# A change to a kernel

A Trainium2 kernel in raw Bass. Each change is traced through the code before it is run; then its result is given, and at the end why.

## The inputs

From the reference program:

~~~python
D_MODEL = 1024
BATCH = 1
SEQ = 128
DEPTH = 2
DEC_BATCH = 1
DEC_SEQ = 512
PAST_LEN = 128
GRID_W = 64
HEAD_DIM = 64
N_HEADS_A = 8
N_KV_A = 2
N_HEADS_B = 8
N_KV_B = 2
A_WIDTH = N_HEADS_A * HEAD_DIM
B_WIDTH = N_HEADS_B * HEAD_DIM
KV_WIDTH_A = N_KV_A * HEAD_DIM
KV_WIDTH_B = N_KV_B * HEAD_DIM
C_WIDTH = 512
C_GROUPS = 4
C_GROUP_DIM = C_WIDTH // C_GROUPS
CHUNK = 128
BLOCK = 128
WINDOW = 128
N_BRANCH = 3
IN_WIDTH = 2 * A_WIDTH + 2 * KV_WIDTH_A + 2 * B_WIDTH + 2 * KV_WIDTH_B + 3 * C_WIDTH
ROPE_BASE = 10000.0
ROPE_FREQS = HEAD_DIM // 4
EPS = 1e-6
NEG_INF = -1e30
DEEPNORM_ALPHA = (2 * DEPTH) ** 0.25
DEEPNORM_BETA = (8 * DEPTH) ** -0.25
kernel_name = 'hybrid_flow_prefix_trunk_step'
_drawn_inputs = setup_inputs
def setup_inputs(seed: int = 0) -> dict:
    key = jax.random.key(seed)
    ks = jax.random.split(key, 32)
    nrm = lambda k, shape, s: jax.random.normal(k, shape, jnp.float32) * s
    D = D_MODEL
    cache_shape = (DEC_BATCH, DEPTH, PAST_LEN, N_KV_A, HEAD_DIM)
    return {
        'x_prompt': nrm(ks[0], (BATCH, SEQ, D), 1.0),
        'x_sample': nrm(ks[1], (DEC_BATCH, DEC_SEQ, D), 1.0),
        'cache_a_k': nrm(ks[2], cache_shape, 1.0),
        'cache_a_v': nrm(ks[3], cache_shape, 1.0),
        'cache_b_k': nrm(ks[4], (DEC_BATCH, DEPTH, PAST_LEN, N_KV_B, HEAD_DIM), 1.0),
        'cache_b_v': nrm(ks[5], (DEC_BATCH, DEPTH, PAST_LEN, N_KV_B, HEAD_DIM), 1.0),
        'c': nrm(ks[6], (DEC_BATCH, D), 1.0),
        'c_ctx': nrm(ks[7], (D,), 1.0),
        'w_mod': nrm(ks[8], (DEPTH, D, 3 * D), D ** -0.5),
        'b_mod': nrm(ks[9], (DEPTH, 3 * D), 0.02),
        'w_in': nrm(ks[10], (DEPTH, D, IN_WIDTH), D ** -0.5),
        'q_norm': 1.0 + nrm(ks[11], (DEPTH, HEAD_DIM), 0.02),
        'k_norm': 1.0 + nrm(ks[12], (DEPTH, HEAD_DIM), 0.02),
        'sink': nrm(ks[13], (DEPTH, N_HEADS_B), 0.5),
        'sgu_g': 1.0 + nrm(ks[14], (DEPTH, C_WIDTH), 0.02),
        'sgu_b': nrm(ks[15], (DEPTH, C_WIDTH), 0.02),
        'w_spatial': nrm(ks[16], (DEPTH, C_GROUPS, CHUNK, CHUNK), CHUNK ** -0.5),
        'b_spatial': nrm(ks[17], (DEPTH, C_GROUPS, CHUNK), 0.02),
        'w_proj_a': nrm(ks[18], (DEPTH, A_WIDTH, D), A_WIDTH ** -0.5 * DEEPNORM_BETA),
        'w_proj_b': nrm(ks[19], (DEPTH, B_WIDTH, D), B_WIDTH ** -0.5 * DEEPNORM_BETA),
        'w_proj_c': nrm(ks[20], (DEPTH, C_WIDTH, D), C_WIDTH ** -0.5 * DEEPNORM_BETA),
        'w_gate': nrm(ks[21], (DEPTH, D, N_BRANCH * D), D ** -0.5),
        'b_gate': nrm(ks[22], (DEPTH, N_BRANCH * D), 0.02),
        'w_out': nrm(ks[23], (DEPTH, D, D), D ** -0.5 * DEEPNORM_BETA),
        'ln_g': 1.0 + nrm(ks[24], (DEPTH, D), 0.02),
        'ln_b': nrm(ks[25], (DEPTH, D), 0.02),
    }
def setup_inputs(seed=0):
    import zlib
    import numpy as np
    out = dict(_drawn_inputs(seed))
    spreads = {}
    factors = {'cache_a_k': 8.0,
     'cache_a_v': 8.0,
     'cache_b_k': 8.0,
     'cache_b_v': 8.0,
     'q_norm': 8.0,
     'k_norm': 9.53,
     'sink': 59.109,
     'sgu_g': 24.467,
     'sgu_b': 24.123,
     'b_spatial': 23.631,
     'b_gate': 8.0}
    for name, (base, spread) in spreads.items():
        noise = np.random.default_rng([zlib.crc32(name.encode()), seed]).standard_normal(out[name].shape)
        drawn = base * np.exp(spread * noise) if base else spread * noise
        out[name] = __import__('jax').numpy.asarray(drawn.astype(out[name].dtype))
    for name, factor in factors.items():
        out[name] = (out[name] * factor).astype(out[name].dtype)
    return out
~~~

## The kernel

This version passes the check below. Parts that the changes do not touch are left out, as marked.

~~~python
from contextlib import ExitStack
import numpy as np
import concourse.bass as bass
from concourse import mybir
P = 128
F32 = mybir.dt.float32
F32R = mybir.dt.float32r
ALU = mybir.AluOpType
ACT = mybir.ActivationFunctionType
AX = mybir.AxisListType
D = 1024
DEPTH = 2
T = 5
LAT = T - 1
TOK = T * P
HALF = TOK // 2
HALF_D = D // 2
HD = 64
NKV = 2
GRP = 4
HEADS = NKV * GRP
KT_D = D // P
BW = 512
KT_B = BW // P
COLS = 256
UK = 4
RAW = 3
RING = 4
EPS = 1e-6
ALPHA = (2 * DEPTH) ** 0.25
NEG = -1e30
CACHE = T
SINK_ROW = 96
UNIT = 1024
BANKS = 8
IN_COLS = {"q_a": 0, "kv_a": 512, "g_a": 768, "q_b": 1280, "kv_b": 1792, "g_b": 2048, "u_c": 2560, "v_c": 3072, "g_c": 3584}
WIDTH = {"q_a": 512, "kv_a": 256, "q_b": 512, "kv_b": 256, "v_c": 512, "out0": 512, "out1": 512}
FIRST_MODS = (0, 4, 1, 5, 2, 6, 3, 7)
def key_slots(br, tile):
    if tile == 0:
        return [(0, None)]
    if br == "a":
        return [(s, None) for s in (1, 2, 3, 4, CACHE)]
    band = [(s, {-1: "before", 0: None, 1: "after"}[s - tile]) for s in (tile - 1, tile, tile + 1) if 1 <= s < T]
    return band + [(CACHE, None)]
def step_slots(br, g):
    if g >= HEADS:
        return [(0, 0, 0)]
    if br == "a":
        return [(s, 1, 4) for s in (CACHE, 1, 2, 3, 4)]
    return [(CACHE, 1, 4)] + [(s, max(1, s - 1), min(4, s + 1)) for s in (1, 2, 3, 4)]
def score_units(br, g):
    if g >= HEADS:
        return ["heads"]
    return [0, 1, 2, 3, "cache"] if br == "a" else [0, 1, 2, 3]
def chunks(stage, n):
    return [("cr", stage[1], stage, i, n) for i in range(n)]
def whole(stage):
    return chunks(stage, 1) + [stage]
SEQUENCE = (0, 1, 2, 3, 8, 4, 5, 6, 7, 9)
def attention(l, br, filler, lag):
    steps = [(g, i) for g in SEQUENCE for i in range(len(step_slots(br, g)))]
    units = {g: [("S", l, br, g, u) for u in range(len(score_units(br, g)))] for g in SEQUENCE}
    out = [*units[0], *units[1], ("row", l, br, 0)]
    filler = list(filler)
    per_step = -(-len(filler) // len(steps)) if filler else 0
    later = []
    def product(n):
        g, i = steps[n]
        out.append(("PV", l, br, g, i))
        if i == len(step_slots(br, g)) - 1:
            out.append(("O", l, br, g))
            if br == "b" and g != SEQUENCE[-1]:
                out.append(("es", l, br, SEQUENCE[SEQUENCE.index(g) + 1]))
            if g >= HEADS or g % 2:
                later.append([2, ("og", l, br, g)])
                later.append([4, ("ol", l, br, g)])
    def tick():
        for item in later:
            item[0] -= 1
        while later and later[0][0] <= 0:
            out.append(later.pop(0)[1])
    for n, (g, i) in enumerate(steps):
        at, count = SEQUENCE.index(g), len(step_slots(br, g))
        out.append(("ST", l, br, g, i))
        if br == "b" and n == 0:
            out.append(("es", l, br, g))
        if i == 0 and at + 1 < len(SEQUENCE):
            out.append(("row", l, br, SEQUENCE[at + 1]))
        if at + 2 < len(SEQUENCE):
            ahead = units[SEQUENCE[at + 2]]
            out.extend(ahead[len(ahead) * i // count:len(ahead) * (i + 1) // count])
        if n >= lag:
            product(n - lag)
        tick()
        out.extend(filler[:per_step])
        del filler[:per_step]
    for n in range(len(steps) - lag, len(steps)):
        product(n)
        tick()
    out.extend(event for _, event in later)
    return out + filler
def spread(main, extra):
    out, n = [], 0
    for i, e in enumerate(main):
        out.append(e)
        want = len(extra) * (i + 1) // len(main)
        out.extend(extra[n:want])
        n = want
    return out
def layer_order(l):
# ... lines 112 to 120 left out
    def mm(name):
        return [("mm", l, name, n) for n in range(KT_D * WIDTH[name] // UNIT)]
    def gate(br, c):
        return ("gT", l, br, c)
    def ins(name):
        return [("in", l, name, t) for t in range(T)]
    out.extend(mm("kv_a"))
    kv = ins("kv_a")
    out.extend(chunks(gate("a", 0), 2)[:1] + kv[0:1] + chunks(gate("a", 0), 2)[1:] + [gate("a", 0)] + kv[1:2])
    q = mm("q_a")
    out.extend([q[0], kv[2], ("kt", l, "a", 0), q[1], ("kt", l, "a", 1), kv[3], q[2], ("kt", l, "a", 2), kv[4], q[3],
                ("kt", l, "a", 3)])
    qs = ins("q_a")
    out.extend([qs[1], *whole(gate("a", 1)), ("kt", l, "a", 4), ("kt", l, "a", CACHE), qs[2], *whole(gate("a", 2)),
                ("qt", l, "a", 1), qs[3], *whole(gate("a", 3)), ("qt", l, "a", 2), qs[4], *whole(("z", l, 0, 0)),
                ("qt", l, "a", 3), qs[0], *whole(("z", l, 0, 1)), ("qt", l, "a", 4), ("qt", l, "a", 0)])
    out.append(("pool", 6, 7))
    filler = []
    for j in range(2, KT_D):
        filler.extend(chunks(("z", l, 0, j), 7))
        filler[-1] = (filler[-1], ("z", l, 0, j))
    out.extend(flat(attention(l, "a", filler, 3)))
    out.append(("pool", 0, 1, 2, 3, 4, 5, 6, 7))
    out.extend(mm("kv_b"))
    kv = ins("kv_b")
    out.extend(("sg", l, j) for j in range(2))
    out.extend([*kv[0:2], *whole(("y", l, 0, 0)), kv[2], *whole(("y", l, 0, 1))])
    out.extend(("sg", l, j) for j in range(2, KT_D))
    q = mm("q_b")
    out.extend([q[0], ("kt", l, "b", 0), ("kt", l, "b", 1), kv[3], q[1], ("kt", l, "b", 2), kv[4], q[2],
                ("kt", l, "b", 3), q[3]])
    qs = ins("q_b")
    out.extend([qs[1], *whole(("y", l, 0, 2)), ("kt", l, "b", 4), ("kt", l, "b", CACHE), qs[2], *whole(("y", l, 0, 3)),
                ("qt", l, "b", 1), qs[3], *whole(("y", l, 0, 4)), ("qt", l, "b", 2), qs[4], *whole(("y", l, 0, 5)),
                ("qt", l, "b", 3), qs[0], *whole(("y", l, 0, 6)), ("qt", l, "b", 4), *whole(("y", l, 0, 7)),
                ("qt", l, "b", 0)])
    for c in range(KT_B):
        out.extend(whole(gate("b", c)))
    out.extend(attention(l, "b", [], 3))
    out.append(("load", l, "late"))
    def gates(r):
        for j in range(0, KT_D, 2):
            mods = {0: [], 1: []}
            if r == 2:
                mods[0] = [("mod", l, 8 + j // 2)]
            if r == 1 and l + 1 < DEPTH:
                mods = {i: [("mod", l + 1, FIRST_MODS[j + i])] for i in range(2)}
            out.extend(whole(("z", l, r, j)))
            out.extend((*m, 0) for m in mods[0])
            if r == 2 and j == 2:
                out.append(("load", l, "x"))
            if r == 2 and j == 6:
                out.extend(whole(("z", l, r, j + 1)))
                out.extend((*m, 1) for m in mods[0])
                out.extend(whole(("y", l, r, j)))
                out.extend(("m", l, i) for i in range(j - 1))
                out.extend(whole(("y", l, r, j + 1)))
            else:
                out.extend(whole(("y", l, r, j)))
                out.extend((*m, 1) for m in mods[0])
                out.extend(whole(("z", l, r, j + 1)))
                out.extend((*m, 0) for m in mods[1])
                out.extend(whole(("y", l, r, j + 1)))
                out.extend((*m, 1) for m in mods[1])
            if r == 2:
                out.append(("bc", l, j // 2))
            out.extend(("col", *m[1:]) for i in range(2) for m in mods[i] if r == 1)
    gates(1)
    out.extend(mm("v_c"))
    vs = ins("v_c")
    for c in range(KT_B):
        out.extend(vs[c:c + 1])
        out.extend(whole(gate("c", c)))
    out.extend([vs[4], ("vn", l)])
    for c in range(KT_B):
        out.extend(whole(gate("u", c)))
    out.extend(("mix", l, g) for g in range(KT_B))
    gates(2)
    if l + 1 < DEPTH:
        out.append(("load", l + 1, "pack"))
    out.extend(("m", l, j) for j in range(KT_D - 3, KT_D))
    out.extend(mm("out0"))
    out.extend(("out", l, half, t) for half in range(2) for t in range(T))
    out.append(("end", l))
    return out
def flat(events):
    for e in events:
        if isinstance(e[0], tuple):
            yield from e
        else:
            yield e
def weight_units(order):
    units, users, freed = [], {}, []
    def add(what, event):
        units.append(what)
        freed.append(event)
        return len(units) - 1
# ... lines 218 to 231 left out
    return units, users, freed
def with_splits(order, freed, lag):
    count, out, started = len(freed), [], False
    due = {n: lag for n in range(RING)}
    turn = 0
# ... lines 237 to 251 left out
    units, users, freed = weight_units(order)
# ... lines 253 to 266 left out
ORDER, LOADS, SPLIT_LOAD, MOD_LOAD, USERS, FREED = complete_order()
def bank_plan():
    place, former, count, holder = {}, {}, [0] * BANKS, [None] * BANKS
    taken, busy = [-1] * BANKS, {}
    free_for_all = set(range(BANKS))
    now, turn = 0, {"S": 0, "ST": 0, "O": 0}
    def take(stage, banks, first=None, until=None):
        if first is None:
            options = [b for b in range(BANKS - banks + 1)
                       if all(b + i in free_for_all and b + i not in busy.values() for i in range(banks))]
            assert options, (stage, busy, now)
            first = min(options, key=lambda b: max(taken[b:b + banks]))
        mine = range(first, first + banks)
        assert not any(b in busy.values() for b in mine), (stage, busy)
        if until is not None:
            for i, b in enumerate(mine):
                busy[(until, i)] = b
        place[stage] = (first, count[first])
        count[first] += 1
        former[stage] = sorted({holder[b] for b in mine} - {None}, key=str)
        for b in mine:
            holder[b] = stage
            taken[b] = now
    for e in ORDER:
        now += 1
        kind = e[0]
        for key in [k for k in busy if k[0] == e]:
            taken[busy.pop(key)] = now
        if kind == "pool":
            free_for_all = set(e[1:])
        elif kind == "mod" and e[3] == 0:
            take(e[:3], 1, until=(*e[:3], 1))
        elif kind in ("col", "bc", "kt", "qt"):
            take(e, 1)
        elif kind in ("h", "mix"):
            take(e, 2)
        elif kind == "cr" and e[3] == 0:
            take(e[2], 2, until=e[2])
        elif kind == "mm" and e[3] == 0:
            for t in range(T):
                stage = ("out", e[1], 0, t) if e[2] == "out0" else ("in", e[1], e[2], t)
                take(stage, 1, until=stage)
        elif kind == "out" and e[2] == 1:
            take(e, 1)
        elif kind in ("S", "row"):
            take(e, 1, turn["S"] % 2)
            turn["S"] += 1
        elif kind == "ST":
            take(e, 1, 2 + turn["ST"] % 2)
            turn["ST"] += 1
        elif kind == "PV" and e[4] == 0:
            stage = ("O",) + e[1:4]
            take(stage, 1, 4 + turn["O"] % 2, until=stage)
            turn["O"] += 1
    return place, former
PLACE, FORMER = bank_plan()
def numbers():
    index, seen = {}, {}
    for e in ORDER:
        kind = e[0]
# ... lines 327 to 336 left out
        index[e] = seen.get(group, 0)
        seen[group] = index[e] + 1
    return index
NO = numbers()
USED_NO = {}
for _e in [e for e in ORDER if e[0] == "mm" and e[3] < KT_D * WIDTH[e[2]] // UNIT - 1]:
    USED_NO[_e] = len(USED_NO) + 1
STAGED_BEFORE_SQ = {}
# ... lines 345 to 350 left out
STEPS = [e for e in ORDER if e[0] == "ST"]
LAST_O = {e[1:3]: e for e in ORDER if e[0] == "O"}
PV_NO = {}
for _e in [e for e in ORDER if e[0] == "PV" and e[4] < len(step_slots(*e[2:4])) - 1]:
    PV_NO[_e] = len(PV_NO) + 1
def k_buffer(t):
    return 0 if t == 0 else 1 + (t - 1) % 2
# ... lines 358 to 377 left out
V_HI, O_DONE, OG_OF, MOD_USER = counts()
ROWS = [e for e in ORDER if e[0] == "row"]
OGS = [e for e in ORDER if e[0] == "og"]
O_STAGES = [e for e in ORDER if e[0] == "O"]
Y_SUMS = [e for e in ORDER if e[0] == "y" and e[2] > 0]
MODS = [e[:3] for e in ORDER if e[0] == "mod" and e[3] == 0]
ES = [e for e in ORDER if e[0] == "es"]
MIXES = [e for e in ORDER if e[0] == "mix"]
PACK = {"b_gate": 3 * KT_D, "norm": 2 * 2 * HD, "sink": HEADS, "cache_k": 2 * NKV * 2 * HD, "cache_v": 2 * P,
        "w_sp": KT_B * P, "b_sp": KT_B * P}
PACK_AT = {}
# ... lines 389 to 392 left out
PACK_SIZE = _at
CONST_SIZE = P + 2 * P + 2 * P + LAT * 2 * HD + 2 * KT_D + DEPTH * 2 * KT_D
def build(nc, a, outs):
    with ExitStack() as ctx:
        def sb(name, shape, dt=F32):
            return ctx.enter_context(nc.sbuf_tensor(name, shape, dt))
        def sem(name):
            return ctx.enter_context(nc.semaphore(name))
# ... lines 401 to 420 left out
        def part(name):
            return pack[:, PACK_AT[name]:PACK_AT[name] + PACK[name]]
# ... lines 423 to 436 left out
        rqk = sb("rqk", [P, 2, HEADS])
        top = sb("top", [P, 3, 2, GRP])
        one_row = sb("one_row", [P, 3, HD], F32R)
        at0 = (nc.sbuf_base + 63) // 64 * 64
        X0, M0, O0, A0 = 0, 20480, 40960, 61440
        ARENA = 53248
        sb("phase_memory", [P, (A0 + ARENA + 64) // 4])
        def at(name, offset, shape, dt=F32):
            size = int(np.prod(shape[1:])) * 4
            assert offset + size <= A0 + ARENA, name
            return nc.alloc_sbuf_tensor_at(name, shape, dt, offset=at0 + offset)
        x = at("x", X0, [P, T, D])
        p_f = at("p_f", X0, [P, 3, BW])
        p_hi = at("p_hi", X0 + 6144, [P, 3, BW], F32R)
        q_m = at("q_m", X0 + 12288, [P, 2, BW], F32R)
        o_inv = at("o_inv", X0 + 16384, [P, BW])
        square = at("square", X0, [P, 2, BW])
        rot_c = at("rot_c", X0 + 4096, [P, BW])
        rot_s = at("rot_s", X0 + 6144, [P, BW])
        q_st = at("q_st", X0 + 8192, [P, 3, BW])
        vn = at("vn", X0, [P, T, BW])
        xn = at("xn", M0, [P, T, D])
        merge = at("merge", M0, [P, KT_D, TOK])
        m_lo = at("m_lo", M0, [P, KT_D, TOK], F32R)
        o_hi = at("o_hi", O0, [P, KT_B, TOK], F32R)
        o_lo = at("o_lo", O0 + 10240, [P, KT_B, TOK], F32R)
        g_t = at("g_t", O0 + 10240, [P, KT_B, TOK])
        hf = at("hf", A0, [P, 2, TOK])
        q_t = at("q_t", A0, [P, HEADS, TOK], F32R)
        k_hi = at("k_hi", A0 + 20480, [P, NKV, TOK + P], F32R)
        k_lo = at("k_lo", A0 + 26624, [P, NKV, TOK + P], F32R)
        vv = at("vv", A0 + 32768, [P, T + 1, 2, 3, HD], F32R)
        p_lo = at("p_lo", A0 + 41984, [P, 3, BW], F32R)
        o_sum = at("o_sum", A0 + 48128, [P, 2, BW])
        sink_row = slice(SINK_ROW, SINK_ROW + 1)
        es, es_hi, es_lo = o_inv[sink_row, :], q_m[sink_row, 0, :], q_m[sink_row, 1, :]
        sgu_g = at("sgu_g", A0, [P, BW])
        sgu_b = at("sgu_b", A0 + 2048, [P, BW])
        c_out = at("c_out", A0 + 4096, [P, 2, TOK])
        m_hi = at("m_hi", A0, [P, KT_D, TOK], F32R)
        gate_bc = at("gate_bc", A0 + 20480, [P, 2, D])
        ln_g_bc = at("ln_g_bc", A0 + 28672, [P, D])
        ln_b_bc = at("ln_b_bc", A0 + 32768, [P, D])
        b_modg_bc = at("b_modg_bc", A0 + 36864, [P, D])
        scaled = at("scaled", A0 + 36864, [P, 2, BW])
        sg = at("sg", A0 + 40960, [P, 2, TOK])
        gy = at("gy", A0 + 46080, [P, 2, TOK])
        x_mid = nc.dram_tensor("x_mid", (T * P, D), F32).ap()
        ps = ctx.enter_context(nc.psum_tensor("ps", [P, BANKS, 512], F32))
        def slot(b, banks=2):
            return ps[:, b:b + banks, :].rearrange("p b n -> p (b n)")
        x_loaded, const_loaded = sem("x_loaded"), sem("const_loaded")
# ... lines 489 to 495 left out
        drained = [sem(f"drained{i}") for i in range(BANKS)]
# ... lines 497 to 501 left out
        es_hi_made, es_lo_made, ones_ready, pv_done = (sem(n) for n in ("es_hi_made", "es_lo_made", "ones_ready", "pv_done"))
# ... lines 503 to 508 left out
        class Tally:
            def __init__(self, step):
                self.step, self.n = step, {}
            def did(self, instruction, semaphore=None):
                s = semaphore or self.step
                instruction.then_inc(s, 1)
                self.n[s.name] = self.n.get(s.name, 0) + 1
                return s, self.n[s.name]
        def wait_filled(eng, stage):
            s, k = PLACE[stage]
            eng.wait_ge(filled[s], k + 1)
            return s
        def wait_drained(eng, stage):
            s, k = PLACE[stage]
            eng.wait_ge(drained[s], k + 1)
        def raw_at(n):
            return n % RAW, 16 * (n // RAW + 1)
        def head_rows(g):
            return slice(HD * (g % 2), HD * (g % 2) + HD)
        def og_part(tile, g):
            return tile[:, g // 2, P:TOK] if g < HEADS else tile[:, 2 * (g - HEADS):2 * (g - HEADS) + 2, 0:P]
        def og_sum(n, g):
            return o_sum[:, n % 2, :] if g < HEADS else o_sum[:, n % 2, 0:2 * P].rearrange("p (c n) -> p c n", c=2)
        def v_blocks(slot_key, kv):
            two = slice(kv, kv + 2)
            return tuple(vv[:, slot_key, n, two, :].rearrange("p s d -> p (s d)") for n in range(2))
        def o_rows(kv):
            return slice(HD * kv, HD * kv + HD)
        with nc.Block() as block:
            @block.sync
            def _(sp):
                splits = 0
                for n in range(len(LOADS)):
                    r, _ = raw_at(n)
                    if n >= RAW:
                        before = LOADS[n - RAW]
                        if before[0] == "mod":
                            if before[3] == 0:
                                sp.wait_ge(mod_half, MODS.index(before[:3]) + 1)
                            else:
                                wait_filled(sp, before[:3])
                        else:
                            splits += 1
# ... lines 552 to 554 left out
                for t in range(T):
                    sp.wait_ge(x_done, T * last + t + 1)
                    dst = outs["y_prompt"][0] if t == 0 else outs["y_sample"][0, (t - 1) * P:t * P, :]
                    sp.dma_start(dst, x[:, t, :]).then_inc(final, 16)
                sp.wait_ge(final, 16 * T)
            @block.tensor
            def _(pe):
                tally = Tally(None)
                did = tally.did
                def begin(stage):
                    for f in FORMER[stage]:
                        wait_drained(pe, f)
                    return PLACE[stage][0]
                def split_product(out, st_hi, st_lo, mv_hi, mv_lo, start, stop):
                    pe.matmul(out, st_hi, mv_hi, start=start, stop=False)
                    pe.matmul(out, st_hi, mv_lo, start=False, stop=False)
                    return pe.matmul(out, st_lo, mv_hi, start=False, stop=stop)
                def tile_product(stage, u, k_first, width, acts, ready):
                    t, b = stage[3], PLACE[stage][0]
                    hi, lo = acts
                    for k in range(UNIT // width):
                        kk = k_first + k
                        if ready is not None:
                            pe.wait_ge(ready, stage[1] * KT_D + kk + 1)
                        cols, tok = slice(k * width, (k + 1) * width), slice(t * P, (t + 1) * P)
                        last = split_product(ps[:, b, 0:width], hi[:, kk, tok], lo[:, kk, tok],
                                             w_hi[:, u % RING, cols], w_lo[:, u % RING, cols], kk == 0, kk == KT_D - 1)
                    return last
# ... lines 583 to 621 left out
                for e in ORDER:
# ... lines 623 to 726 left out
                    elif kind == "ST":
# ... lines 728 to 730 left out
                        s = begin(e)
                        n = NO[("row",) + e[1:4]]
                        if i == 0:
                            wait_drained(pe, ("row",) + e[1:4])
                        key = slice(slot_key * P, (slot_key + 1) * P)
                        if g < HEADS:
                            cols = slice((t0 - 1) * P, t1 * P)
                            q = q_t[:, g, t0 * P:(t1 + 1) * P]
                            masks = [(t, m) for t in range(t0, t1 + 1) for k, m in key_slots(br, t) if k == slot_key and m]
                        else:
                            cols = slice(0, BW)
                            q = q_t[:, kv * GRP:(kv + 1) * GRP, 0:P]
                            masks = []
                        pe.matmul(ps[:, s, cols], k_hi[:, kv, key], q, start=True, stop=False)
                        last = pe.matmul(ps[:, s, cols], k_lo[0:HD + 1, kv, key], q_m[0:HD + 1, n % 2, cols],
                                         start=False, stop=not masks)
                        for t, m in masks:
                            last = pe.matmul(ps[:, s, (t - 1) * P:t * P], ident_r[:, :], mask_r[:, 1 if m == "before" else 0, :],
                                             start=False, stop=(t, m) == masks[-1])
                        did(last, filled[s])
                    elif kind == "PV":
                        _, l, br, g, i = e
                        step = ("ST",) + e[1:]
                        ends = i == len(step_slots(br, g)) - 1
                        slot_key, t0, t1 = step_slots(br, g)[i]
                        kv = g // GRP if g < HEADS else g - HEADS
                        stage = ("O", l, br, g)
                        b = begin(stage) if i == 0 else PLACE[stage][0]
                        cols = slice((t0 - 1) * P, t1 * P) if g < HEADS else slice(0, BW)
                        n = NO[step]
                        high, low = v_blocks(slot_key, kv)
                        pe.wait_ge(p_hi_made, n + 1)
                        pe.matmul(ps[:, b, cols], high, p_hi[:, n % 3, cols], start=i == 0, stop=False)
                        pe.matmul(ps[:, b, cols], low, p_hi[:, n % 3, cols], start=False, stop=False)
                        pe.wait_ge(p_lo_made, n + 1)
                        last = pe.matmul(ps[:, b, cols], high, p_lo[:, n % 3, cols], start=False, stop=ends and br == "a")
                        if ends and br == "b":
                            n = NO[("es", l, br, g)]
                            pe.wait_ge(es_lo_made, n + 1)
                            one = one_row[SINK_ROW:SINK_ROW + 1, kv:kv + 2, :].rearrange("p s d -> p (s d)")
                            pe.matmul(ps[:, b, :], one, es_hi, start=False, stop=False)
                            last = pe.matmul(ps[:, b, :], one, es_lo, start=False, stop=True)
                        did(last, filled[b] if ends else pv_done)
                    elif kind == "mix":
                        _, l, g = e
                        s = begin(e)
                        pe.wait_ge(vn_ready, T * (l + 1))
                        for t in range(T):
                            last = pe.matmul(slot(s)[:, t * P:(t + 1) * P], vn[:, t, g * P:(g + 1) * P], w_sp_t[:, g, :],
                                             start=True, stop=True)
                        did(last, filled[s])
                    elif kind == "out" and e[2] == 1:
                        begin(e)
                        for n, u in enumerate(USERS[("out1", e[1])]):
                            if e[3] == 0:
                                pe.wait_ge(w_ready, u + 1)
# ... lines 787 to 789 left out
            def _(act):
                tally = Tally(act_step)
                did = tally.did
                def load(sm, dst, src):
                    act.dma_start(dst, src).then_inc(sm, 16)
                load(const_loaded, consts[:, :], a["consts"])
                for t in range(T):
# ... lines 797 to 802 left out
                def split_hi(n):
                    r, full = raw_at(SPLIT_LOAD[n])
                    act.wait_ge(raw_full[r], full)
                    if n >= RING:
                        free = FREED[n - RING]
                        if free in USED_NO:
                            act.wait_ge(w_used, USED_NO[free])
                        elif free[0] == "mm":
                            wait_filled(act, ("out", free[1], 0, T - 1) if free[2] == "out0" else ("in", *free[1:3], T - 1))
                        else:
                            wait_filled(act, free)
                    did(act.activation(w_hi[:, n % RING, :], raw[:, r, :], ACT.Copy), hi_made)
                def normalise(l, t):
                    act.wait_ge(nmr_ready, T * l + t + 1)
                    did(act.activation(x[:, t, :], x[:, t, :], ACT.Identity, bias=nmr[:, t:t + 1], scale=rstd[:, t:t + 1]),
                        x_normed)
                for e in ORDER:
# ... lines 820 to 830 left out
                    elif kind == "load" and e[2] == "x":
                        l = e[1]
                        wait_filled(act, ("mix", l, KT_B - 1))
                        if l:
                            act.wait_ge(x_kept, 16 * T)
# ... lines 836 to 891 left out
                    elif kind == "ST":
# ... lines 893 to 895 left out
                        if n >= 3:
# ... lines 897 to 900 left out
                            else:
                                wait_filled(act, ("O",) + product[1:4])
                        _, t0, t1 = step_slots(br, g)[i]
                        cols = slice((t0 - 1) * P, t1 * P) if g < HEADS else slice(0, BW)
                        did(act.activation(p_f[:, n % 3, cols], ps[:, s, cols], ACT.Exp), drained[s])
                        wait_drained(act, e)
                        did(act.activation(p_hi[:, n % 3, cols], p_f[:, n % 3, cols], ACT.Copy), p_hi_made)
                    elif kind == "es":
                        _, l, br, g = e
                        n = NO[e]
                        row = ("row",) + e[1:]
                        wait_drained(act, row)
                        if n:
                            wait_filled(act, ("O",) + ES[n - 1][1:])
                        heads = [(slice(0, BW), g)] if g < HEADS else [(slice(i * P, (i + 1) * P), (g - HEADS) * GRP + i)
                                                                      for i in range(GRP)]
                        for cols, head in heads:
                            tok = did(act.activation(es[:, cols], q_m[HD:HD + 1, NO[row] % 2, cols].bitcast(F32), ACT.Exp,
                                                     bias=sink[SINK_ROW:SINK_ROW + 1, head:head + 1]))
                        act.wait_ge(*tok)
                        did(act.activation(es_hi, es, ACT.Copy), es_hi_made)
                    elif kind == "og":
                        _, l, br, g = e
                        n = NO[e]
                        act.wait_ge(og_ready, n + 1)
                        if (l, br) != (0, "a") and g == 1:
                            wait_filled(act, ("y", l - (br == "a"), 2 if br == "a" else 0, KT_D - 1))
                        did(act.activation(og_part(o_hi, g), og_sum(n, g), ACT.Copy), o_hi_made)
                    elif kind == "gT":
                        _, l, br, c = e
# ... lines 931 to 933 left out
                        if c == 0 and (l or br != "a"):
                            before = {"a": ("y", l - 1, 2, KT_D - 1), "b": ("y", l, 0, KT_D - 1), "c": ("y", l, 1, KT_D - 1)}[br]
                            wait_filled(act, before)
                        did(act.activation(g_t[:, c, :].rearrange("p (b n) -> p b n", b=2), ps[:, s:s + 2, 0:HALF], ACT.Silu),
                            drained[s])
# ... lines 939 to 974 left out
            def _(dve):
# ... lines 976 to 979 left out
                def after(token):
                    dve.wait_ge(*token)
                def ask_rstd(instruction):
                    asked[0] += 1
                    return did(instruction, var_ready)
                def await_rstd():
                    dve.wait_ge(rstd_ready, asked[0])
                def moments(t, halves):
                    for n, src in enumerate(halves):
                        tok = did(dve.bn_stats(bn[:, t, n, :], src))
                    after(tok)
                    return dve.bn_aggr(mv[:, t, :], bn[:, t, 0:len(halves), :])
                def drain(instruction, stage):
                    did(instruction, drained[PLACE[stage][0]])
                    wait_drained(dve, stage)
                def rotate(dst, src, tab, heads, dup, stage):
                    half = HD // 2
                    rc = rot_c[:, 0:heads * HD].rearrange("p (h d) -> p h d", h=heads)
# ... lines 998 to 1069 left out
                def apply_ln_g(l, t):
                    dve.wait_ge(x_normed, T * l + t + 1)
                    did(dve.tensor_tensor(x[:, t, :], x[:, t, :], ln_g_bc[:, :], ALU.mult), x_scaled)
# ... lines 1073 to 1075 left out
                for e in ORDER:
# ... lines 1077 to 1185 left out
                    elif kind == "S":
# ... lines 1187 to 1199 left out
                        if i == len(units) - 1:
                            for earlier in range(len(units)):
                                wait_drained(dve, ("S", l, br, g, earlier))
                            if br == "a" and g < HEADS:
                                did(dve.tensor_tensor(best, best, top[:, c, 1, :], ALU.max), top_ready)
                            elif br == "a":
                                did(dve.tensor_scalar(best, best, 1.0, None, ALU.mult), top_ready)
                            elif g < HEADS:
                                did(dve.tensor_scalar(best, best, sink[:, g:g + 1], None, ALU.max), top_ready)
                            else:
                                did(dve.tensor_tensor(best, best, sink[:, (g - HEADS) * GRP:(g - HEADS + 1) * GRP], ALU.max),
                                    top_ready)
                    elif kind == "row":
                        _, l, br, g = e
                        n = NO[e]
                        s = PLACE[e][0]
                        if g < HEADS:
                            src, dst = q_t[0:HD, g, P:TOK], q_m[0:HD, n % 2, :]
                        else:
                            kv = g - HEADS
                            src = q_t[0:HD, kv * GRP:(kv + 1) * GRP, 0:P]
                            dst = q_m[0:HD, n % 2, :].rearrange("p (h n) -> p h n", h=GRP)
                        if n >= 2:
                            before = ROWS[n - 2]
                            wait_filled(dve, ("ST",) + before[1:] + (len(step_slots(*before[2:])) - 1,))
                            if before[2] == "b":
                                dve.wait_ge(es_hi_made, NO[("es",) + before[1:]] + 1)
                        did(dve.tensor_copy(dst, src))
                        wait_filled(dve, e)
                        did(dve.tensor_scalar(q_m[HD:HD + 1, n % 2, :], ps[0:1, s, :], -1.0, None, ALU.mult), drained[s])
                    elif kind == "es":
                        n = NO[e]
                        dve.wait_ge(es_hi_made, n + 1)
                        did(dve.tensor_tensor(es_lo, es, es_hi, ALU.subtract), es_lo_made)
                    elif kind == "O":
                        _, l, br, g = e
                        b = wait_filled(dve, e)
                        n = NO[OG_OF[e]]
                        if n >= 2:
                            dve.wait_ge(o_done, O_DONE[("ol",) + OGS[n - 2][1:]])
                        kv = g // GRP if g < HEADS else g - HEADS
                        mine, sums = o_rows(kv), o_rows(1 - kv)
                        if NO[e]:
                            wait_drained(dve, O_STAGES[NO[e] - 1])
                        after(did(dve.reciprocal(o_inv[0:HD, :], ps[sums, b, :])))
                        if g < HEADS:
                            did(dve.tensor_tensor(o_sum[head_rows(g), n % 2, :], ps[mine, b, :], o_inv[0:HD, :], ALU.mult),
                                drained[b])
                        else:
                            for odd in range(2):
# ... lines 1250 to 1254 left out
                    elif kind == "gT" and e[2] == "u":
                        _, l, _, c = e
                        s = wait_filled(dve, e)
                        if c == 0:
                            wait_drained(dve, ("gT", l, "c", KT_B - 1))
                        g2 = g_t[:, c, :].rearrange("p (b n) -> p b n", b=2)
                        did(dve.tensor_tensor(g2, ps[:, s:s + 2, 0:HALF], g2, ALU.mult), drained[s])
# ... lines 1262 to 1314 left out
            def _(pool):
# ... lines 1316 to 1318 left out
                def root(out, src, eps):
                    asked[0] += 1
                    pool.wait_ge(var_ready, asked[0])
                    n = out.shape[-1]
                    pool.wait_ge(*did(pool.tensor_scalar(with_eps[:, 0:n], src, eps, None, ALU.add)))
                    did(pool.tensor_tensor(out, with_eps[:, 0:n], minus_half[:, 0:n], ALU.pow), rstd_ready)
                def add_ln_b(l, t):
                    pool.wait_ge(x_scaled, T * l + t + 1)
                    did(pool.tensor_tensor(x[:, t, :], x[:, t, :], ln_b_bc[:, :], ALU.add), x_done)
# ... lines 1328 to 1387 left out
_OUTS = {"y_prompt": (1, P, D), "y_sample": (1, 4 * P, D), "state_a_k": (1, DEPTH, P, NKV, HD),
         "state_a_v": (1, DEPTH, P, NKV, HD), "state_b_k": (1, DEPTH, P, NKV, HD), "state_b_v": (1, DEPTH, P, NKV, HD)}
PLAIN = ("x_prompt", "x_sample", "b_mod", "sgu_g", "sgu_b", "ln_g", "ln_b")
def rope_constants():
    grid_w, freqs, n = 64, HD // 4, 4 * P
    row = np.repeat(np.arange(n // grid_w, dtype=np.float32), grid_w)
    col = np.tile(np.arange(grid_w, dtype=np.float32), n // grid_w)
    inv = np.power(np.float32(10000.0), -np.arange(freqs, dtype=np.float32) / np.float32(freqs))
    ang = np.concatenate([row[:, None] * inv, col[:, None] * inv], axis=-1)
    c, s = np.cos(ang), np.sin(ang)
    both = np.stack([np.concatenate([c, c], -1), np.concatenate([-s, s], -1)], axis=1)
    return np.ascontiguousarray(both.reshape(4, P, 2, HD).transpose(1, 0, 2, 3)).astype(np.float32)
def k_tiles(w):
    return w.reshape(-1, P, w.shape[-1]).transpose(1, 0, 2)
# ... lines 1402 to 1432 left out
    def over_partitions(v):
        return np.broadcast_to(v.reshape(1, -1), (P, v.size))
# ... lines 1435 to 1459 left out
def kernel(**inputs):
# ... lines 1461 to 1468 left out
    for name, v in laid.items():
        v = np.ascontiguousarray(v)
        arrays[f"in_{name}"] = v
        args[name] = nc.dram_tensor(f"in_{name}", v.shape, mybir.dt.from_np(v.dtype), kind="ExternalInput").ap()
    for name, shape in _OUTS.items():
        outs[name] = nc.dram_tensor(name, shape, F32, kind="ExternalOutput").ap()
    build(nc, args, outs)
    r = _run(nc, [arrays], core_ids=[0])
    return tuple(r.results[0][name] for name in _OUTS)
~~~

## The check

Each version is built for the chip and then run in the instruction-level simulator with its race detector on. The run must end, and the outputs must be finite and agree with the reference within bounds. A version can fail by a data race, a semaphore race, a deadlock, NaN or inf, wrong values, a read of memory that it has not written, or a refusal by the build. The simulator fills memory that was never written with NaN and refuses most reads of bytes that still belong to an earlier tile. The race detector takes semaphore waits and drains, with what follows from them, as order. Queue order serves between TensorE's matmuls and transposes, except in the row-tile case below; on another engine it does not order a compute instruction's write after an earlier compute instruction's read, whatever the distance. It also counts as data races, when nothing orders them, two engines on one PSUM bank and 32-partition quadrant, reads included; two matmuls from different row tiles of one tiling mode into one bank and quadrant; and two Pool instructions in which different Q7 cores both read or both write the same 16 partitions, the cores being counted from each operand's start partition. A wait on an engine's compute instruction covers its earlier compute instructions. Most reads of SBUF or PSUM bytes last written under another tensor's name are refused, padding included.

## Change 1, to the kernel above

~~~diff
--- before.py
+++ after.py
@@ -58,46 +58,55 @@
 def whole(stage):
     return chunks(stage, 1) + [stage]
 SEQUENCE = (0, 1, 2, 3, 8, 4, 5, 6, 7, 9)
-def attention(l, br, filler, lag):
+def attention(l, br, filler, lag, row_ahead, score_ahead):
     steps = [(g, i) for g in SEQUENCE for i in range(len(step_slots(br, g)))]
-    units = {g: [("S", l, br, g, u) for u in range(len(score_units(br, g)))] for g in SEQUENCE}
-    out = [*units[0], *units[1], ("row", l, br, 0)]
+    first = {g: steps.index((g, 0)) for g in SEQUENCE}
+    early = {n: [] for n in range(-1, len(steps))}
+    start = -1
+    for g in SEQUENCE:
+        units = [("S", l, br, g, u) for u in range(len(score_units(br, g)))]
+        end = max(first[g] - score_ahead, -1)
+        for i, e in enumerate(units):
+            early[start + (end - start) * (i + 1) // len(units)].append(e)
+        early[max(first[g] - row_ahead, -1)].append(("row", l, br, g))
+        start = end
+    for n in early:
+        early[n].sort(key=lambda e: (e[0] == "S", SEQUENCE.index(e[3])) if n >= 0 else (SEQUENCE.index(e[3]), e[0] == "row"))
     filler = list(filler)
     per_step = -(-len(filler) // len(steps)) if filler else 0
-    later = []
+    out, later = list(early[-1]), []
+    if br == "b":
+        out.extend(("es", l, br, g) for g in SEQUENCE[:1])
     def product(n):
         g, i = steps[n]
         out.append(("PV", l, br, g, i))
         if i == len(step_slots(br, g)) - 1:
-            out.append(("O", l, br, g))
-            if br == "b" and g != SEQUENCE[-1]:
-                out.append(("es", l, br, SEQUENCE[SEQUENCE.index(g) + 1]))
+            at = SEQUENCE.index(g)
+            later.append([1, ("O", l, br, g)])
+            if br == "b" and at + 2 < len(SEQUENCE):
+                later.append([1, ("es", l, br, SEQUENCE[at + 2])])
             if g >= HEADS or g % 2:
-                later.append([2, ("og", l, br, g)])
-                later.append([4, ("ol", l, br, g)])
+                later.append([3, ("og", l, br, g)])
+                later.append([5, ("ol", l, br, g)])
     def tick():
         for item in later:
             item[0] -= 1
-        while later and later[0][0] <= 0:
-            out.append(later.pop(0)[1])
+        for item in [i for i in later if i[0] <= 0]:
+            out.append(item[1])
+            later.remove(item)
     for n, (g, i) in enumerate(steps):
-        at, count = SEQUENCE.index(g), len(step_slots(br, g))
         out.append(("ST", l, br, g, i))
-        if br == "b" and n == 0:
-            out.append(("es", l, br, g))
-        if i == 0 and at + 1 < len(SEQUENCE):
-            out.append(("row", l, br, SEQUENCE[at + 1]))
-        if at + 2 < len(SEQUENCE):
-            ahead = units[SEQUENCE[at + 2]]
-            out.extend(ahead[len(ahead) * i // count:len(ahead) * (i + 1) // count])
+        if br == "b" and n == 2:
+            out.append(("es", l, br, SEQUENCE[1]))
+        out.extend(early[n])
+        tick()
         if n >= lag:
             product(n - lag)
-        tick()
         out.extend(filler[:per_step])
         del filler[:per_step]
     for n in range(len(steps) - lag, len(steps)):
+        tick()
         product(n)
-        tick()
     out.extend(event for _, event in later)
     return out + filler
 def spread(main, extra):
@@ -139,7 +148,7 @@
     for j in range(2, KT_D):
         filler.extend(chunks(("z", l, 0, j), 7))
         filler[-1] = (filler[-1], ("z", l, 0, j))
-    out.extend(flat(attention(l, "a", filler, 3)))
+    out.extend(flat(attention(l, "a", filler, 3, 2, 4)))
     out.append(("pool", 0, 1, 2, 3, 4, 5, 6, 7))
     out.extend(mm("kv_b"))
     kv = ins("kv_b")
@@ -156,16 +165,19 @@
                 ("qt", l, "b", 0)])
     for c in range(KT_B):
         out.extend(whole(gate("b", c)))
-    out.extend(attention(l, "b", [], 3))
+    out.extend(attention(l, "b", [], 3, 2, 4))
     out.append(("load", l, "late"))
     def gates(r):
         for j in range(0, KT_D, 2):
+            mix = [("mix", l, KT_B - 1)] if (r, j) == (2, 0) else []
             mods = {0: [], 1: []}
             if r == 2:
                 mods[0] = [("mod", l, 8 + j // 2)]
             if r == 1 and l + 1 < DEPTH:
                 mods = {i: [("mod", l + 1, FIRST_MODS[j + i])] for i in range(2)}
-            out.extend(whole(("z", l, r, j)))
+            out.extend(whole(("z", l, r, j)) + mix)
+            if mix:
+                out.extend(whole(("z", l, r, 1)))
             out.extend((*m, 0) for m in mods[0])
             if r == 2 and j == 2:
                 out.append(("load", l, "x"))
@@ -178,7 +190,8 @@
             else:
                 out.extend(whole(("y", l, r, j)))
                 out.extend((*m, 1) for m in mods[0])
-                out.extend(whole(("z", l, r, j + 1)))
+                if not mix:
+                    out.extend(whole(("z", l, r, j + 1)))
                 out.extend((*m, 0) for m in mods[1])
                 out.extend(whole(("y", l, r, j + 1)))
                 out.extend((*m, 1) for m in mods[1])
@@ -187,14 +200,12 @@
             out.extend(("col", *m[1:]) for i in range(2) for m in mods[i] if r == 1)
     gates(1)
     out.extend(mm("v_c"))
-    vs = ins("v_c")
+    out.extend([*ins("v_c"), ("vn", l)])
     for c in range(KT_B):
-        out.extend(vs[c:c + 1])
         out.extend(whole(gate("c", c)))
-    out.extend([vs[4], ("vn", l)])
     for c in range(KT_B):
         out.extend(whole(gate("u", c)))
-    out.extend(("mix", l, g) for g in range(KT_B))
+        out.extend(("mix", l, c - 1) for _ in range(c > 0))
     gates(2)
     if l + 1 < DEPTH:
         out.append(("load", l + 1, "pack"))
@@ -275,7 +286,7 @@
             options = [b for b in range(BANKS - banks + 1)
                        if all(b + i in free_for_all and b + i not in busy.values() for i in range(banks))]
             assert options, (stage, busy, now)
-            first = min(options, key=lambda b: max(taken[b:b + banks]))
+            first = min(options, key=lambda b: (b % banks, max(taken[b:b + banks])))
         mine = range(first, first + banks)
         assert not any(b in busy.values() for b in mine), (stage, busy)
         if until is not None:
@@ -309,7 +320,7 @@
         elif kind == "out" and e[2] == 1:
             take(e, 1)
         elif kind in ("S", "row"):
-            take(e, 1, turn["S"] % 2)
+            take(e, 1, (0, 1, 6, 7)[turn["S"] % (2 if e[2] == "a" else 4)])
             turn["S"] += 1
         elif kind == "ST":
             take(e, 1, 2 + turn["ST"] % 2)
@@ -448,8 +459,8 @@
         x = at("x", X0, [P, T, D])
         p_f = at("p_f", X0, [P, 3, BW])
         p_hi = at("p_hi", X0 + 6144, [P, 3, BW], F32R)
-        q_m = at("q_m", X0 + 12288, [P, 2, BW], F32R)
-        o_inv = at("o_inv", X0 + 16384, [P, BW])
+        q_m = at("q_m", X0 + 12288, [P, 3, BW], F32R)
+        o_inv = at("o_inv", X0 + 18432, [P, BW])
         square = at("square", X0, [P, 2, BW])
         rot_c = at("rot_c", X0 + 4096, [P, BW])
         rot_s = at("rot_s", X0 + 6144, [P, BW])
@@ -469,7 +480,9 @@
         p_lo = at("p_lo", A0 + 41984, [P, 3, BW], F32R)
         o_sum = at("o_sum", A0 + 48128, [P, 2, BW])
         sink_row = slice(SINK_ROW, SINK_ROW + 1)
-        es, es_hi, es_lo = o_inv[sink_row, :], q_m[sink_row, 0, :], q_m[sink_row, 1, :]
+        es = o_inv[sink_row, :]
+        es_halves = [(q_m[sink_row, 0, :], q_m[sink_row, 1, :])]
+        es_halves.append(tuple(k_lo[sink_row, v, 0:BW] for v in range(NKV)))
         sgu_g = at("sgu_g", A0, [P, BW])
         sgu_b = at("sgu_b", A0 + 2048, [P, BW])
         c_out = at("c_out", A0 + 4096, [P, 2, TOK])
@@ -742,7 +755,7 @@
                             q = q_t[:, kv * GRP:(kv + 1) * GRP, 0:P]
                             masks = []
                         pe.matmul(ps[:, s, cols], k_hi[:, kv, key], q, start=True, stop=False)
-                        last = pe.matmul(ps[:, s, cols], k_lo[0:HD + 1, kv, key], q_m[0:HD + 1, n % 2, cols],
+                        last = pe.matmul(ps[:, s, cols], k_lo[0:HD + 1, kv, key], q_m[0:HD + 1, n % 3, cols],
                                          start=False, stop=not masks)
                         for t, m in masks:
                             last = pe.matmul(ps[:, s, (t - 1) * P:t * P], ident_r[:, :], mask_r[:, 1 if m == "before" else 0, :],
@@ -768,6 +781,7 @@
                             n = NO[("es", l, br, g)]
                             pe.wait_ge(es_lo_made, n + 1)
                             one = one_row[SINK_ROW:SINK_ROW + 1, kv:kv + 2, :].rearrange("p s d -> p (s d)")
+                            es_hi, es_lo = es_halves[n % 2]
                             pe.matmul(ps[:, b, :], one, es_hi, start=False, stop=False)
                             last = pe.matmul(ps[:, b, :], one, es_lo, start=False, stop=True)
                         did(last, filled[b] if ends else pv_done)
@@ -911,14 +925,16 @@
                         row = ("row",) + e[1:]
                         wait_drained(act, row)
                         if n:
-                            wait_filled(act, ("O",) + ES[n - 1][1:])
+                            act.wait_ge(es_lo_made, n)
+                        if n >= 2:
+                            wait_filled(act, ("O",) + ES[n - 2][1:])
                         heads = [(slice(0, BW), g)] if g < HEADS else [(slice(i * P, (i + 1) * P), (g - HEADS) * GRP + i)
                                                                       for i in range(GRP)]
                         for cols, head in heads:
-                            tok = did(act.activation(es[:, cols], q_m[HD:HD + 1, NO[row] % 2, cols].bitcast(F32), ACT.Exp,
+                            tok = did(act.activation(es[:, cols], q_m[HD:HD + 1, NO[row] % 3, cols].bitcast(F32), ACT.Exp,
                                                      bias=sink[SINK_ROW:SINK_ROW + 1, head:head + 1]))
                         act.wait_ge(*tok)
-                        did(act.activation(es_hi, es, ACT.Copy), es_hi_made)
+                        did(act.activation(es_halves[n % 2][0], es, ACT.Copy), es_hi_made)
                     elif kind == "og":
                         _, l, br, g = e
                         n = NO[e]
@@ -1214,22 +1230,23 @@
                         n = NO[e]
                         s = PLACE[e][0]
                         if g < HEADS:
-                            src, dst = q_t[0:HD, g, P:TOK], q_m[0:HD, n % 2, :]
+                            src, dst = q_t[0:HD, g, P:TOK], q_m[0:HD, n % 3, :]
                         else:
                             kv = g - HEADS
                             src = q_t[0:HD, kv * GRP:(kv + 1) * GRP, 0:P]
-                            dst = q_m[0:HD, n % 2, :].rearrange("p (h n) -> p h n", h=GRP)
-                        if n >= 2:
-                            before = ROWS[n - 2]
+                            dst = q_m[0:HD, n % 3, :].rearrange("p (h n) -> p h n", h=GRP)
+                        if n >= 3:
+                            before = ROWS[n - 3]
                             wait_filled(dve, ("ST",) + before[1:] + (len(step_slots(*before[2:])) - 1,))
                             if before[2] == "b":
                                 dve.wait_ge(es_hi_made, NO[("es",) + before[1:]] + 1)
                         did(dve.tensor_copy(dst, src))
                         wait_filled(dve, e)
-                        did(dve.tensor_scalar(q_m[HD:HD + 1, n % 2, :], ps[0:1, s, :], -1.0, None, ALU.mult), drained[s])
+                        did(dve.tensor_scalar(q_m[HD:HD + 1, n % 3, :], ps[0:1, s, :], -1.0, None, ALU.mult), drained[s])
                     elif kind == "es":
                         n = NO[e]
                         dve.wait_ge(es_hi_made, n + 1)
+                        es_hi, es_lo = es_halves[n % 2]
                         did(dve.tensor_tensor(es_lo, es, es_hi, ALU.subtract), es_lo_made)
                     elif kind == "O":
                         _, l, br, g = e
~~~

### Trace

1. The diff, in order.
 - `attention`: gains `row_ahead` and `score_ahead`. "S" and "row" events go into per-step lists `early[n]`. "es" events move. "O", "es", "og" and "ol" become delayed events, with `tick()` before `product`.
 - Both calls pass `3, 2, 4`.
 - `layer_order`: "mix" moves between the u gates, the last mix follows the first z of `gates(2)`, z(2,1) moves ahead, and v_c inputs all come first.
 - `take`: pairs prefer even banks.
 - "S"/"row" banks: 0, 1 in "a"; 0, 1, 6, 7 in "b".
 - `q_m` grows from 2 to 3 buffers, and `o_inv` moves to X0+18432.
 - `es_halves`: two hi/lo pairs, the second in row 96 of `k_lo`.
 - PE, ACT and DVE index `q_m` by `n % 3` and take the halves by `n % 2`. ACT "es" waits on `es_lo_made` n and on the O of es n-2. DVE "row" waits on row n-3.

2. Step tables for branch "b". `step_slots("b", g)` for g < 8 has 1 + 4 = 5 entries, and for g = 8 or 9 it has 1. With SEQUENCE (0,1,2,3,8,4,5,6,7,9), `first` is 0:0, 1:5, 2:10, 3:15, 8:20, 4:21, 5:26, 6:31, 7:36, 9:41. There are 42 steps. Rows go to `early[max(first[g] - 2, -1)]`:
 - g 0: -1
 - g 1: 3
 - g 2: 8
 - g 3: 13
 - g 8: 18
 - g 4: 19
 - g 9: 39
 Score ends (first - 4) are -1, 1, 6, 11, 16, 17, 22, 27, 32, 37. Each group's scores end before its row.

3. Does each "es" follow its "row" in ORDER? The question matters because PE, ACT, DVE and Pool walk the same list. Group 0: row in `early[-1]`, copied into `out`, then es 0 appended. Order holds. Group 2: PV of step 4 is emitted at n = 7 and appends `[1, es 2]`. At n = 8 the list gets ST, `early[8]` with row 2, then `tick()` emits O 0 and es 2. Order holds. Group 8: PV of step 14 at n = 17, es 8 at n = 18 after `early[18]`. Holds. Group 4: PV of step 19 at n = 22, es 4 at 23, row at 19. Holds. Group 9 (last): PV of group 6's step 35 at n = 38, es at 39 after `early[39]`. Holds.

4. Group 1 has its own line: `if br == "b" and n == 2: out.append(("es", l, br, SEQUENCE[1]))`. It stands before `out.extend(early[n])`, at n = 2. Row 1 is in `early[3]`. So ORDER reads: ST step 2, es 1, `early[2]`, ..., ST step 3, row 1. This es precedes its row.

5. What do the engines do there?
 - ACT "es" for group 1: `row = ("row",) + e[1:]; wait_drained(act, row)`. The wait is `drained[s] >= k + 1`, with s, k from PLACE of row 1.
 - The only increment for that stage is DVE's `did(dve.tensor_scalar(q_m[HD:HD + 1, n % 3, :], ps[0:1, s, :], ...), drained[s])` in the "row" branch.
 - DVE "es" for group 1: `dve.wait_ge(es_hi_made, n + 1)`, incremented only by ACT's Copy at the end of its own "es".
 With n = 1 in layer 0, DVE waits for `es_hi_made` >= 2 while 1 has arrived. ACT waits for row 1's drain, which DVE issues after that wait.

6. Could some other drain on the bank satisfy ACT's count early? `count[first]` rises once per stage, and k equals the number of stages placed before row 1 on that bank. Later stages of that bank cannot be filled first: PE's `begin` waits for the FORMER stage's drain, and row 1 is that former stage. Those later drains also come after row 1 in list order. The count k + 1 therefore needs row 1's own drain. The S stages before it supply at most k.

7. Could a different list order reach the engines? `with_splits` and `complete_order` are partly left out. Their names and arguments (`order, freed, lag`) and the `RING` lag concern weight splits; the printed lines show no moving of "es" or "row". The old text emitted row 1 at step 0 and es 1 after group 0's last PV, so row came first and this cycle did not exist. The unseen lines are not relied on to mend it.

8. Does PE run past it? Steps 3 and 4 belong to group 0 and could be issued if their banks are drained, but ST of group 1 waits with `wait_drained(pe, ("row",) + e[1:4])`. PE, ACT and DVE therefore all stop.

9. Does anything fail before this point? It lies in layer 0, after branch "a".
 - Branch "a": `tick()` runs before `product`, so at n = 24 O 8 is emitted before PV of group 4 begins. O banks alternate 4, 5, and `busy` is released in time.
 - `q_m`: 12288 + 3·2048 = 18432, `o_inv` to 20480 = M0. No overlap with `xn`.
 - Row n reuses buffer n % 3 behind the last ST of row n-3. PE reads `q_m` only in those STs, and ACT's es read is covered by `es_hi_made`.
 - `p_f`, `p_hi` and `p_lo` are reused three steps later behind PV n-3; PE queue order has ST n before PV n-3, and ST n does not need that PV. No cycle.

10. `es_halves[1]`: `k_lo` row 96, 512 columns of 768 (TOK + P). ST reads `k_lo[0:HD + 1]`, rows 0 to 64, so row 96 is apart. ACT writes its hi half and DVE its lo half under the name `k_lo` before PE reads them. The DVE inputs `o_inv` and `k_lo` both start at partition 96, one quadrant. The single `es` buffer is guarded by `es_lo_made` >= n before es n. Whether kt's hidden writes touch row 96 is not shown; they precede attention.

11. Bank planning: in "b", S uses 6 and 7 and nothing else takes banks during attention. The even preference only orders the same options, yet it alters later occupancy; pairs beside five held singles cannot be totalled without the left-out order. The early mix takes two banks after the u pair is released. No assertion failure is derived.

12. Weighing. The cycle of steps 4 to 6 is certain on every schedule: DVE's es 1 stands before DVE's row 1, and ACT's es 1 needs row 1. It arises in the first "b" attention. The bank-plan assertion is only an unproved possibility at build time, and no earlier race was found. The forecast is that the run stops with DVE waiting on `es_hi_made` and ACT on row 1's `drained`.

Verdict before the run: it deadlocks (chance of passing: 3 in 100).

### Result

The version deadlocked.

~~~text
DeadlockException: Deadlock detected!
simulate(): machine quiescent with 24 timeline(s) still parked — deadlock:
  core 0 I-11683: parked on SemWait { wait: SyncWait { sync_type: semaphore, id: 132, ant_name: Some("drained6"), wait_mode: sem_ge_imm, wait_value: Some(20), wait_reg: None }, receive_overhead_ns: 4 }
  core 0 I-14083: parked on SemWait { wait: SyncWait { sync_type: semaphore, id: 148, ant_name: Some("es_hi_made"), wait_mode: sem_ge_imm, wait_value: Some(2), wait_reg: None }, receive_overhead_ns: 7 }
  core 0 I-16009: parked on SemWait { wait: SyncWait { sync_type: semaphore, id: 146, ant_name: Some("p_hi_made"), wait_mode: sem_ge_imm, wait_value: Some(46), wait_reg: None }, receive_overhead_ns: 35 }
[cut]
~~~

## Why change 1 failed

Another version passed the same check. Against the failing version:

~~~diff
--- before.py
+++ after.py
@@ -96,9 +96,9 @@
             later.remove(item)
     for n, (g, i) in enumerate(steps):
         out.append(("ST", l, br, g, i))
-        if br == "b" and n == 2:
+        out.extend(early[n])
+        if br == "b" and n == first[SEQUENCE[1]] - row_ahead:
             out.append(("es", l, br, SEQUENCE[1]))
-        out.extend(early[n])
         tick()
         if n >= lag:
             product(n - lag)
~~~

The code decides this: PE, ACT, DVE and Pool walk the same `ORDER`, and the list puts es 1 before row 1. In branch "b", `first[1]` is 5, so `early[max(first[g] - row_ahead, -1)]` puts row 1 in `early[3]`. But `if br == "b" and n == 2:` emits es 1 at step 2, ahead even of `early[2]`.

ACT's es 1 executes `wait_drained(act, row)`. Counting S/row turns, branch "a" has 52 and row 1 is the 11th of "b", so turn 62 and bank 6. That matches the parked `drained6` wait for 20. The base count of 19 rests on left-out lines.

Only DVE's row 1 supplies that drain. DVE is parked earlier, at es 1, on `dve.wait_ge(es_hi_made, n + 1)`, value 2. ACT's own es 1 would raise it, so the two wait on each other. The third wait, `p_hi_made` 46, belongs to step 42 + 3, which ACT never reaches. Its waiter is likely the maker of `p_lo`, whose lines are left out.

The repair moves `out.extend(early[n])` ahead and tests `n == first[SEQUENCE[1]] - row_ahead`, that is 3, so row 1 precedes es 1. That cures the cycle. The Trainium skill's page on debugging hangs names unsatisfiable semaphore waits as a cause of hangs, so a chip would stop too (not run).

The trace in hindsight. The forecast was right. Steps 4 and 5 decided it, and the message confirms their `es_hi_made` >= 2. Step 8 is imprecise: before the row wait, `begin` for step 5 waits on ST step 3's drain (both on bank 3), which ACT never gives. Step 9's "PE reads `q_m` only in those STs" is false: PE also reads row 96 of `q_m` through `es_halves[0]` in the last PV. Step 11's "nothing else takes banks during attention" is false: ST takes 2 and 3, PV takes 4 and 5. Step 7 met left-out lines; the result shows they did not mend the order. Step 1 lists "og" and "ol" among the events that become delayed, but the old text already delayed them; only "O" and "es" are new there. The failing version reached the simulator, which settles step 11's doubt about bank assertions; the other version's pass settles step 10's about hidden writes, for the simulator.

To carry over. When a change reschedules events in a list that several engines walk, compute each event's position and check that every wait's producer stands before its consumer, or that nothing ahead of the producer on its engine needs that consumer. Test one-off insertions with a literal step number against the formula that places their producers.
